# A change to a kernel

A Trainium2 kernel in raw Bass. Each change is traced through the code before it is run; then its result is given, and at the end why.

## The inputs

From the reference program:

~~~python
D_MODEL = 1024
BATCH = 1
SEQ = 1024
DEPTH = 1
DEC_BATCH = 8
DEC_SEQ = 16
PAST_LEN = 1024
CHUNK = 64
WINDOW = 128
HEAD_DIM = 64
N_HEADS_A = D_MODEL // (2 * HEAD_DIM)
N_KV_A = 2
GQA_GROUP = N_HEADS_A // N_KV_A
N_HEADS_B = D_MODEL // (2 * HEAD_DIM)
DK_B = 64
DV_B = 64
Q_A = N_HEADS_A * HEAD_DIM
KV_A = N_KV_A * HEAD_DIM
W_B = N_HEADS_B * DK_B
V_B = N_HEADS_B * DV_B
IN_WIDTH = Q_A + 2 * KV_A + 2 * W_B + 2 * V_B
SPLITS = (Q_A, Q_A + KV_A, Q_A + 2 * KV_A, Q_A + 2 * KV_A + W_B,
          Q_A + 2 * KV_A + 2 * W_B, Q_A + 2 * KV_A + 2 * W_B + V_B)
MIX_WIDTH = Q_A + V_B
N_EXPERTS = 16
N_GROUPS = 4
EXPERTS_PER_GROUP = N_EXPERTS // N_GROUPS
TOP_K = 2
D_EXPERT = D_MODEL // 2
RMS_EPS = 1e-6
NEG_INF = -1e30
kernel_name = 'hymba_swa_sink_hgrn2_grouped_moe_stream_step'
_drawn_inputs = setup_inputs
def setup_inputs(seed: int = 0) -> dict:
    key = jax.random.key(seed)
    ks = jax.random.split(key, 24)
    f32 = jnp.float32
    R = min(WINDOW, PAST_LEN)
    def nrm(k, shape, scale):
        return jax.random.normal(k, shape, f32) * scale
    return {
        'x_prompt': nrm(ks[0], (BATCH, SEQ, D_MODEL), 1.0),
        'x_sample': nrm(ks[1], (DEC_BATCH, DEC_SEQ, D_MODEL), 1.0),
        'cache_k': nrm(ks[2], (DEPTH, DEC_BATCH, R, N_KV_A, HEAD_DIM), 1.0),
        'cache_v': nrm(ks[3], (DEPTH, DEC_BATCH, R, N_KV_A, HEAD_DIM), 1.0),
        'state_hgrn': nrm(ks[4], (DEPTH, DEC_BATCH, N_HEADS_B, DK_B, DV_B), 0.5),
        'c_prompt': nrm(ks[5], (BATCH, D_MODEL), 1.0),
        'c_sample': nrm(ks[6], (DEC_BATCH, D_MODEL), 1.0),
        'w_ada': nrm(ks[7], (DEPTH, D_MODEL, 6 * D_MODEL), 0.5 * D_MODEL ** -0.5),
        'b_ada': nrm(ks[8], (DEPTH, 6 * D_MODEL), 0.02),
        'ln1': 1.0 + nrm(ks[9], (DEPTH, D_MODEL), 0.02),
        'ln2': 1.0 + nrm(ks[10], (DEPTH, D_MODEL), 0.02),
        'w_in': nrm(ks[11], (DEPTH, D_MODEL, IN_WIDTH), D_MODEL ** -0.5),
        'q_norm': 1.0 + nrm(ks[12], (DEPTH, HEAD_DIM), 0.02),
        'k_norm': 1.0 + nrm(ks[13], (DEPTH, HEAD_DIM), 0.02),
        'sinks': nrm(ks[14], (DEPTH, N_HEADS_A), 1.0),
        'lb_param': nrm(ks[15], (DEPTH, N_HEADS_B * DK_B), 0.5),
        'o_norm': 1.0 + nrm(ks[16], (DEPTH, DV_B), 0.02),
        'w_out': nrm(ks[17], (DEPTH, MIX_WIDTH, D_MODEL), MIX_WIDTH ** -0.5),
        'w_router': nrm(ks[18], (D_MODEL, N_EXPERTS), D_MODEL ** -0.5),
        'router_bias': nrm(ks[19], (N_EXPERTS,), 0.01),
        'w_e_gate': nrm(ks[20], (DEPTH, N_EXPERTS, D_MODEL, D_EXPERT), D_MODEL ** -0.5),
        'w_e_up': nrm(ks[21], (DEPTH, N_EXPERTS, D_MODEL, D_EXPERT), D_MODEL ** -0.5),
        'w_e_down': nrm(ks[22], (DEPTH, N_EXPERTS, D_EXPERT, D_MODEL), D_EXPERT ** -0.5),
    }
def setup_inputs(seed=0):
    import zlib
    import numpy as np
    out = dict(_drawn_inputs(seed))
    spreads = {}
    factors = {'ln1': 2.814,
     'q_norm': 22.847,
     'k_norm': 2.798,
     'sinks': 25.248,
     'o_norm': 5.174,
     'cache_v': 4.403,
     'ln2': 6.901,
     'router_bias': 3.51}
    for name, (base, spread) in spreads.items():
        noise = np.random.default_rng([zlib.crc32(name.encode()), seed]).standard_normal(out[name].shape)
        drawn = base * np.exp(spread * noise) if base else spread * noise
        out[name] = __import__('jax').numpy.asarray(drawn.astype(out[name].dtype))
    for name, factor in factors.items():
        out[name] = (out[name] * factor).astype(out[name].dtype)
    return out
~~~

## The kernel

This version passes the check below. Parts that the changes do not touch are left out, as marked.

~~~python
from contextlib import ExitStack
import concourse.bass as bass
from concourse import mybir
F32 = mybir.dt.float32
F32R = mybir.dt.float32r
I32 = mybir.dt.int32
ALU = mybir.AluOpType
ACT = mybir.ActivationFunctionType
AX_X = mybir.AxisListType.X
P = 128
D = 1024
KC = D // P
TP = 8
NT = TP + 1
NB = 8
L = 16
HD = 64
NKV = 2
G = 4
QW = 512
# ... lines 21 to 24 left out
NE = 16
# ... lines 26 to 42 left out
def last_bc(ap, n):
    return ap.to_broadcast(list(ap.shape)[:-1] + [n])
class Chain:
    def __init__(self, eng, sem, base=0, turn=0, per=0):
        self.eng, self.sem, self.base, self.turn, self.per, self.k = eng, sem, base, turn, per, 0
    def __call__(self, ins):
        self.k += 1
        ins.then_inc(self.sem, 1)
        self.eng.wait_ge(self.sem, self.turn * self.per + (self.base + self.k))
    def done(self):
        assert self.k == self.per, (self.k, self.per)
def one(t):
    return slice(t, t + 1) if isinstance(t, int) else bass.ds(t, 1)
def tile_kind(t):
    return one(t // TP)
# ... lines 58 to 65 left out
GROUPS = (("i", CIB, QW), ("f", CFB, QW), ("q", CQB, QW), ("kv", CK, 2 * KW), ("qa", CQ, QW), ("g", CGB, QW))
BY_WEIGHT = ("f", "q")
JOBS = [(g, n) for g, (name, _, _) in enumerate(GROUPS) for n in range(4 * NCH if name in BY_WEIGHT else NT)]
FIRST_JOB = [next(i for i, job in enumerate(JOBS) if job[0] == g) for g in range(len(GROUPS))]
# ... lines 70 to 73 left out
TOK_RING = 3
WR = 32
def early_buffers(b):
    at = b["shared"]
    return (at[:, 0:D].rearrange("p (n w) -> p n w", w=KW), at[:, D:2 * D].rearrange("p (n w) -> p n w", w=KW),
            at[:, 2 * D:4 * D].rearrange("p (a n) -> p a n", a=4), at[:, 4 * D:4 * D + TOK])
def stream_layer(nc, x, cond, cache_k, cache_v, state_in, w_ada, b_ada, ln1, ln2, w_in, q_norm, k_norm,
                 sinks, o_norm, w_out, w_router, router_bias, w_gate, w_up, w_down,
                 y, k_prompt, v_prompt, s_prompt, k_sample, v_sample, s_sample):
    d = dict(
        x=x, w_out=w_out, w_router=w_router, w_gate=w_gate, w_up=w_up, w_down=w_down, y=y,
        mod_rows=nc.dram_tensor("mod_rows_d", (NT, 3 * D), F32).ap(), out_gate=nc.dram_tensor("out_gate_d", (NT, D), F32).ap(),
        feat=nc.dram_tensor("feat_d", (P, 4, 4, ROWS), F32).ap(), tok=nc.dram_tensor("tok_d", (ROWS, TOK), F32).ap(),
        h2=nc.dram_tensor("h2_d", (TABLE, D), F32).ap())
    top = ExitStack()
    with top:
        def sb(ctx, name, shape, dt=F32):
            return ctx.enter_context(nc.sbuf_tensor(name, shape, dt))
        def sem(name):
            return top.enter_context(nc.semaphore(name))
        b = dict(
            psum=top.enter_context(nc.psum_tensor("psum", [P, 8, 512], F32)), ident=sb(top, "ident", [P, P]),
            logit=sb(top, "logit", [P, NT, NE]), list_info=sb(top, "list_info", [1, INFO_W], I32),
            list_row=sb(top, "list_row", [P, SLOTS], I32), list_kind=sb(top, "list_kind", [P, SLOTS], I32),
            list_gate=sb(top, "list_gate", [P, SLOTS]), s_const=sem("s_const"))
        mid = ExitStack()
        with mid:
            b["level_mask"] = sb(mid, "level_mask", [P, len(LEVELS), HD])
            b["shared"] = sb(mid, "shared", [P, 6 * D])
            for name in ("cache_loaded", "cachev_loaded", "feat_in", "tok_in"):
                b[name] = sem(name)
# ... lines 105 to 107 left out
            b["w_out"] = sb(mid, "w_out_raw", [P, KC, D])
            b["w_ol"] = nc.alloc_sbuf_tensor_at("w_ol", [P, KC, D], F32R, offset=low_at)
            b.update(
                mix_p=sb(mid, "mix_p", [P, 2, KC, P]), w_oh=sb(mid, "w_oh", [P, KC, D], F32R),
                w_r=sb(mid, "w_r", [P, KC, WR]), feat0=sb(mid, "feat0", [P, 4, QW]), tok0=sb(mid, "tok0", [P, TOK]),
                feat0_loaded=sem("feat0_loaded"), tok0_loaded=sem("tok0_loaded"))
            sampling(nc, b, d, sinks, state_in, s_sample)
            mixing(nc, b, d, x, sinks, s_prompt)
        b.update(
            w_gu=sb(top, "w_gu", [P, 2, 2, KC, DE]), w_dn=sb(top, "w_dn", [P, 2, DE // P, D]),
            gu_loaded=[sem("gu_loaded0"), sem("gu_loaded1")], dn_loaded=[sem("dn_loaded0"), sem("dn_loaded1")])
        route(nc, b, d, router_bias)
        experts(nc, b, d)
def load_expert(sp, b, d, e, par, after_gu=None, after_dn=None):
    if after_gu:
        sp.wait_ge(*after_gu)
    for j, w in enumerate((d["w_gate"], d["w_up"])):
        sp.dma_start(b["w_gu"][:, par, j, :, :], w[one(e), :, :].rearrange("a (k p) n -> p (a k) n", p=P)).then_inc(b["gu_loaded"][par], 16)
    if after_dn:
        sp.wait_ge(*after_dn)
    sp.dma_start(b["w_dn"][:, par, :, :], d["w_down"][one(e), :, :].rearrange("a (k p) n -> p (a k) n", p=P)).then_inc(b["dn_loaded"][par], 16)
def slope(h):
    return 2.0 ** (-8.0 * (h + 1) / (NKV * G))
def projection(nc, b, d, x, cache_k, cache_v, cond, w_ada, b_ada, ln1, ln2, w_in, q_norm, k_norm, o_norm, k_prompt, v_prompt, k_sample, v_sample):
    psum, ident, level_mask, s_const = b["psum"], b["ident"], b["level_mask"], b["s_const"]
    feat_d, tok_d, mod_rows_d, out_gate_d = d["feat"], d["tok"], d["mod_rows"], d["out_gate"]
    X0, J0, ADA, TURN = 0, 2, 6, 7
    with ExitStack() as ctx:
# ... lines 136 to 138 left out
        def sem(name):
            sems.append(nc.alloc_semaphore("p_" + name))
            return sems[-1]
# ... lines 142 to 147 left out
        x_in, h_tmp = work[:, 0:2 * D].rearrange("p (a n) -> p a n", a=2), work[:, 2 * D:3 * D].rearrange("p (k r) -> p k r", r=P)
# ... lines 149 to 168 left out
        s = {n: sem(n) for n in names}
        x_loaded = [sem(f"x_loaded{i}") for i in range(2)]
        w_loaded = [sem(f"w_loaded{i}") for i in range(2)]
        stage_loaded = [sem(f"stage_loaded{i}") for i in range(STAGES)]
        f_stored = [sem(f"f_stored{i}") for i in range(2)]
        tok_stored = [sem(f"tok_stored{i}") for i in range(TOK_RING)]
# ... lines 175 to 203 left out
        def _(sp):
            def load_w(g):
                _, a, n = GROUPS[g]
# ... lines 207 to 218 left out
            def store_rows():
                sp.wait_ge(s["row_done"], SB + 1)
                for j in range(2):
                    at = slice(j * 512, (j + 1) * 512)
                    for dst, row, half in ((mod_rows_d[:, at], 1, 0), (mod_rows_d[:, D + j * 512:D + (j + 1) * 512], 1, 64),
                                           (mod_rows_d[:, 2 * D + j * 512:2 * D + (j + 1) * 512], 2, 0), (out_gate_d[:, at], 2, 64)):
                        sp.dma_start(dst, mod4[half + 32 * j:half + 32 * j + NT, row, :]).then_inc(s["rows_stored"], 16)
# ... lines 226 to 242 left out
            for n, src in enumerate((q_norm, k_norm)):
                sp.dma_start(norm_w[:, n, :], src.partition_broadcast(P)).then_inc(s["consts_loaded"], 16)
# ... lines 245 to 250 left out
            for n, (g, i) in enumerate(JOBS):
# ... lines 252 to 282 left out
                src = tok[:, tok_use(n) % TOK_RING, :]
                done = tok_stored[tok_use(n) % TOK_RING]
                sp.wait_ge(s["tok_ready"], tok_use(n) + 1)
                if name == "q":
                    c, j = i // NCH, i % NCH
                    sp.dma_start(feat_d[:, QB, c, j * CW:(j + 1) * CW], src[:, 0:CW]).then_inc(done, 16)
                elif name == "kv":
                    sp.dma_start(tok_d[tile_cols(i), TOK_K:TOK], src[:, 0:2 * KW]).then_inc(done, 16)
                    if i >= TP - 1:
                        k_out, v_out = ((k_prompt, v_prompt), (k_sample, v_sample))[i - (TP - 1)]
                        sp.dma_start(k_out, src[:, 0:KW]).then_inc(done, 16)
                        sp.dma_start(v_out, src[:, KW:2 * KW]).then_inc(done, 16)
                else:
                    a = {"i": TOK_I, "qa": TOK_Q, "g": TOK_G}[name]
                    sp.dma_start(tok_d[tile_cols(i), a:a + QW], src).then_inc(done, 16)
# ... lines 298 to 304 left out
        def _(pool):
# ... lines 306 to 319 left out
            for n, (g, i) in enumerate(JOBS):
# ... lines 321 to 326 left out
                elif name == "qa":
                    pool.wait_ge(s["t1_ready"], nth(n, "kv", "qa") + 1)
                    pool.sem_inc(s["waits_alone"], 1)
# ... lines 330 to 343 left out
        def _(pe):
# ... lines 345 to 372 left out
            for n, (g, i) in enumerate(JOBS):
                name, _, width = GROUPS[g]
# ... lines 375 to 404 left out
        def _(act):
# ... lines 406 to 423 left out
            def split(g, part):
# ... lines 425 to 428 left out
                ks = slice(2 * part, 2 * part + 2)
                act.sem_inc(s["waits_alone"], 1)
                a(w_h[:, g % 2, ks, 0:width], w_raw[:, g % 2, ks, 0:width], ACT.Copy).then_inc(s["wh_ready"], 1)
# ... lines 432 to 437 left out
            for n, (g, i) in enumerate(JOBS):
# ... lines 439 to 448 left out
                if name in ("i", "q"):
                    if tok_stores_before(n):
                        act.wait_ge(tok_stored[tok_use(n) % TOK_RING], tok_stores_before(n))
                    act.sem_inc(s["waits_alone"], 1)
# ... lines 453 to 456 left out
                    act.sem_inc(s["act_freed"], 1)
                elif name == "f":
# ... lines 459 to 467 left out
                    act.sem_inc(s["waits_alone"], 1)
# ... lines 469 to 489 left out
        def _(dve):
# ... lines 491 to 501 left out
            def split(g, part):
                width = GROUPS[g][2]
                dve.wait_ge(s["wh_ready"], 4 * g + part + 1)
                ks = slice(2 * part, 2 * part + 2)
                w = w_raw[:, g % 2, ks, 0:width]
                dve.tensor_tensor(w_l[:, g % 2, ks, 0:width], w, w_h[:, g % 2, ks, 0:width].bitcast(F32), ALU.subtract).then_inc(s["wl_ready"], 1)
# ... lines 508 to 546 left out
            for n, (g, i) in enumerate(JOBS):
# ... lines 548 to 552 left out
                elif name == "f":
# ... lines 554 to 567 left out
                    dve.sem_inc(s["dve_freed"], 1)
                elif name in ("kv", "qa"):
# ... lines 570 to 581 left out
                    dve.sem_inc(s["dve_freed"], 1)
                elif name == "g":
# ... lines 584 to 593 left out
                    dve.sem_inc(s["dve_freed"], 1)
# ... lines 595 to 604 left out
OUT_A, OUT_B, M0, M1, M2, M3, PJ0, PJ1 = range(8)
# ... lines 606 to 610 left out
def sampling(nc, b, d, sinks, state_in, s_sample):
    psum, ident, mix_s = b["psum"], b["ident"], b["mix_p"][:, 1, :, :]
    KS = WIN + L
    BP = NB // 2
    FIRST_LEVEL = LEVELS.index(L // 2)
    NL = len(LEVELS) - FIRST_LEVEL
    with ExitStack() as ctx:
# ... lines 618 to 620 left out
        def sem(name):
            sems.append(nc.alloc_semaphore("s_" + name))
            return sems[-1]
        cache_k_sb, cache_v_sb, feat, tok = early_buffers(b)
        v_new = sb("v_new", [L, NB, KW])
        state = sb("state", [P, 4, NB, HD])
# ... lines 627 to 646 left out
        gap = sb("gap", [P, NL, QW])
        k_l = gap
        q_l = sb("q_l", [P, NL, QW // 2])
        pair = sb("pair", [P, 2, 4, P])
# ... lines 651 to 664 left out
        s = {n: sem(n) for n in names}
# ... lines 666 to 672 left out
        def _(sp):
            rows = slice(TP * P, NT * P)
            sp.dma_start(v_new[:, :, :], d["tok"][rows, TOK_V:TOK].rearrange("(n l) w -> l n w", l=L)).then_inc(s["vnew_loaded"], 16)
            sp.dma_start(tok[:, TOK_G:TOK_Q], d["tok"][rows, TOK_G:TOK_Q]).then_inc(s["gate_loaded"], 16)
# ... lines 677 to 689 left out
            sp.dma_start(w_r[:, :, 0:NE], d["w_router"].rearrange("(k p) n -> p k n", p=P)).then_inc(s["operands_in"], 16)
            sp.wait_ge(s["zeros_made"], 1)
            for half in (slice(0, D // 2), slice(D // 2, D)):
                sp.dma_start(d["h2"][ROWS:TABLE, half], zeros[:, :]).then_inc(s["operands_in"], 16)
                sp.dma_start(d["y"][ROWS:TABLE, half], zeros[:, :]).then_inc(s["operands_in"], 16)
            load_feat(sp, d, 0, b["feat0"], b["feat0_loaded"])
            load_tok(sp, d, 0, b["tok0"], b["tok0_loaded"])
            sp.wait_ge(s["state_ready"], 1)
# ... lines 698 to 704 left out
        def _(pool):
# ... lines 706 to 728 left out
        def _(pe):
            def level(i):
# ... lines 731 to 733 left out
                else:
                    pe.wait_ge(s["pair_ready"], i)
# ... lines 736 to 798 left out
            pe.wait_ge(s["pair_ready"], NL)
# ... lines 800 to 826 left out
        def _(act):
# ... lines 828 to 837 left out
            for i in range(NL):
                act.wait_ge(s["gap_ready"], i + 1)
                a(gap[:, i, :], gap[:, i, :], ACT.Exp).then_inc(s["gap_exp"], 1)
            a(exp_b[:, :], cum, ACT.Exp).then_inc(s["expb_ready"], 1)
            act.wait_ge(s["cache_turned"], 1)
            a(cache_t[:, :, :], psum[:, M0:M0 + 2, :].rearrange("p a (n t) -> p (a n) t", t=P), ACT.Copy).then_inc(s["cache_t_ready"], 1)
# ... lines 844 to 855 left out
            a(pc_t[:, :, :], psum[:, M0:M0 + 2, :].rearrange("p a (n t) -> p (a n) t", t=P), ACT.Copy).then_inc(s["pt_ready"], 1)
# ... lines 857 to 871 left out
        def _(dve):
# ... lines 873 to 892 left out
            for i in range(NL):
# ... lines 894 to 896 left out
                dve.tensor_tensor(q_l[:, i, :].rearrange("p (n h) -> p n h", h=h), second(q_b),
                                  second(gap[:, i, :]), ALU.mult).then_inc(s["lv_ready"], 1)
            dve.wait_ge(s["pair_clear"], 1)
            def place(i):
                h = LEVELS[FIRST_LEVEL + i]
                dve.wait_ge(s["lv_mm"], 2 * (i + 1))
                for a in range(2):
                    out = pair[:, a, :, :].rearrange("p e (n two h) -> p e n two h", two=2, h=h)[:, :, :, 1, :]
                    m = bc(b["level_mask"][:, FIRST_LEVEL + i, :].rearrange("p (n h) -> p n h", h=h).bitcast(I32), 1, 4)
                    src = psum[:, PJ0 + a, 0:4 * HD].rearrange("p (e n h) -> p e n h", e=4, h=h)
                    ins = dve.copy_predicated(out, m, src)
                ins.then_inc(s["pair_ready"], 1)
# ... lines 909 to 925 left out
            for kv in range(NKV):
                src = psum[:, M0 + 2 * kv:M0 + 2 * kv + 2, :].rearrange("p a (b n) -> p a b n", b=2)[:, :, :, 0:KS]
# ... lines 928 to 950 left out
            dve.tensor_tensor(new, new, psum[:, M0:M0 + 4, :].rearrange("p c (n v) -> p (c n) v", v=HD), ALU.add).then_inc(s["state_ready"], 1)
# ... lines 952 to 961 left out
def mixing(nc, b, d, x, sinks, s_prompt):
    psum, ident, logit = b["psum"], b["ident"], b["logit"]
    OA, OB, M0, M1, S0, S1, W0, W1 = range(8)
    NL = len(LEVELS)
    GAPS = 3
    NU = NT
    with ExitStack() as ctx:
# ... lines 969 to 971 left out
        def sem(name):
            sems.append(nc.alloc_semaphore("m_" + name))
            return sems[-1]
# ... lines 975 to 994 left out
        gap = sb("gap", [P, GAPS, QW])
        prod, head_cols = sb("prod", [P, QW]), sb("head_cols", [P, 2])
        q_l = sb("q_l", [P, 2, QW // 2])
        pair = sb("pair", [P, 2, 4, P])
        state = sb("state", [P, 4, HD])
# ... lines 1000 to 1006 left out
        s = {n: sem(n) for n in names}
        x_loaded, x2_stored = ([sem(f"{n}{i}") for i in range(2)] for n in ("x_loaded", "x2_stored"))
        feat_loaded, tok_loaded = (b["feat0_loaded"], sem("feat1_loaded")), (b["tok0_loaded"], sem("tok1_loaded"))
# ... lines 1010 to 1013 left out
        def alone(eng):
            eng.sem_inc(s["waits_alone"], 1)
        def tile_of(u):
            return TP if u == 0 else u - 1
        def rows(t):
# ... lines 1019 to 1029 left out
        def _(sp):
# ... lines 1031 to 1040 left out
            def load_x(u):
                if u >= 2:
                    sp.wait_ge(s["x2_ready"], u - 1)
                sp.dma_start(x_in[:, u % 2, :], x[rows(tile_of(u)), :]).then_inc(x_loaded[u % 2], 16)
            def store(u):
                sp.wait_ge(s["x2_ready"], u + 1)
                sp.dma_start(d["y"][rows(tile_of(u)), :], x2[:, u % 2, :]).then_inc(x2_stored[u % 2], 16)
            def store_h2(u):
                sp.wait_ge(s["h2_ready"], u + 1)
                sp.dma_start(d["h2"][rows(tile_of(u)), :], h2[:, :]).then_inc(s["h2_stored"], 16)
            sp.dma_start(sink[:, :], sinks.partition_broadcast(P)).then_inc(s["sinks_loaded"], 16)
            load_x(0)
            for i in range(3):
                sp.dma_start(table[:, i, 0, :], d["mod_rows"][0, i * D:(i + 1) * D].partition_broadcast(P)).then_inc(s["table_loaded"], 16)
                for n in range(NB):
                    sp.dma_start(table[n * L:(n + 1) * L, i, 1, :],
                                 d["mod_rows"][n + 1, i * D:(i + 1) * D].partition_broadcast(L)).then_inc(s["table_loaded"], 16)
# ... lines 1058 to 1067 left out
            sp.wait_ge(s["state_ready"], TP + 1)
            for h in range(2):
                sp.dma_start(s_prompt.rearrange("(c h) k v -> h k c v", h=2)[h], state[h * HD:(h + 1) * HD, :, :]).then_inc(s["stored"], 16)
# ... lines 1071 to 1078 left out
        def _(pool):
            pool.iota(dist[:, 0, :], pattern=[[-1, 2 * P]], base=P, channel_multiplier=1,
                      allow_small_or_imprecise_dtypes=True).then_inc(s["dist_made"], 1)
            def make_gap(t, i):
                n = t * NL + i
                h = LEVELS[i]
                if n >= GAPS:
                    pool.wait_ge(s["lv_mm"], 2 * (n - GAPS + 1))
# ... lines 1087 to 1091 left out
            def widen(t, half):
                pool.wait_ge(s["rec_ready"], 2 * t + half + 1)
# ... lines 1094 to 1097 left out
                pool.tensor_copy(rec_wide[:, 2 * half:2 * half + 2, :, :], bc(by_head, 3, HD)).then_inc(s["wide_ready"], 1)
            for t in range(TP):
# ... lines 1100 to 1106 left out
                pool.tensor_tensor(prod[:, :], fts(t, KB), fts(t, QB), ALU.mult).then_inc(s["prod_ready"], 1)
# ... lines 1108 to 1116 left out
                pool.tensor_tensor(f4(k_d[:, :]), f4(fts(t, EK)), last_bc(f4(fts(t, CUM))[:, :, P - 1:P], P), ALU.add).then_inc(s["kgap_ready"], 1)
# ... lines 1118 to 1130 left out
        def _(pe):
            def turn4(dst, src, done):
                for c in range(4):
                    last = pe.transpose(psum[:, dst, c * P:(c + 1) * P], src[:, c * P:(c + 1) * P], ident[:, :])
                last.then_inc(done, 1)
            def fill(u, k, diagonal_of=None):
# ... lines 1137 to 1140 left out
                for n in range(2):
                    cols = slice(n * 512, (n + 1) * 512)
# ... lines 1143 to 1164 left out
            def turn_logits(u):
                pe.wait_ge(s["part_ready"], u + 1)
                pe.matmul(psum[:, OB, P:P + NE], part_t[:, :], pick_e[:, :], start=True, stop=True).then_inc(s["logit_mm"], 1)
# ... lines 1168 to 1170 left out
            def scores(t, a):
# ... lines 1172 to 1174 left out
                for i in range(2):
                    for kv in range(NKV):
                        r = slice(kv * HD, (kv + 1) * HD)
                        last = pe.matmul(psum[:, S0 + kv, i * 256:i * 256 + 256], q_t[r, 2 * a + i, :], k_t[r, :], start=True, stop=True)
                last.then_inc(s["score_mm"], 1)
            def turn_probs(t, a):
                pe.wait_ge(s["probs_ready"], t * 2 + a + 1)
                for half in range(2):
                    for j in range(4):
                        last = pe.transpose(psum[:, S0 + half, j * P:(j + 1) * P], score[:, j, half * P:(half + 1) * P], ident[:, :])
                last.then_inc(s["probs_turned"], 1)
            def values(t, a):
                pe.wait_ge(s["pt_ready"], t * 2 + a + 1)
                pe.wait_ge(s["v_ready"], t + 1)
                for half in range(2):
                    for kv in range(NKV):
                        n = half * 4 + kv * 2
                        last = pe.matmul(psum[kv * HD:(kv + 1) * HD, OA, a * 256:(a + 1) * 256], v_sb[:, half, kv * HD:(kv + 1) * HD],
                                         p_t[:, n:n + 2, :].rearrange("p i q -> p (i q)"), start=(half == 0), stop=(half == 1))
# ... lines 1194 to 1197 left out
                    last = pe.transpose(psum[:, OB, g * P:(g + 1) * P], rec_wide[:, g, :, :].rearrange("p k d -> p (k d)"), ident[:, :])
                last.then_inc(s["rec_turned"], 1)
            def level(t, i):
                n = t * NL + i
                pe.wait_ge(s["lv_ready"], n + 1)
                if i == 0:
                    pe.wait_ge(s["pair_clear"], t + 1)
                else:
                    pe.wait_ge(s["pair_ready"], n)
                for h in range(8):
                    r = slice((h % 2) * HD, (h % 2 + 1) * HD)
                    c = h // 2
                    last = pe.matmul(psum[:, M0 + h % 2, c * HD:(c + 1) * HD], gap[r, n % GAPS, c * P:(c + 1) * P],
                                     q_l[r, i % 2, c * HD:(c + 1) * HD], start=True, stop=True)
                    if h >= 6:
                        last.then_inc(s["lv_mm"], 1)
            def turn_qk(t):
                pe.wait_ge(tok_loaded[t % 2], 16 * (t // 2 + 1))
                if t:
                    pe.wait_ge(s["pt_ready"], 2 * t)
                qk = toks(t, TOK_Q, QW + KW)
                for c in range(5):
                    last = pe.transpose(psum[:, S0 + c // 4, (c % 4) * P:(c % 4 + 1) * P], qk[:, c * P:(c + 1) * P], ident[:, :])
                last.then_inc(s["qk_turned"], 1)
            def diagonal(t, c):
                if c == 0:
                    pe.wait_ge(s["prod_ready"], t + 1)
                last = pe.matmul(psum[:, M0, 2 * c:2 * c + 2], prod[:, c * P:(c + 1) * P], head_cols[:, :], start=True, stop=True)
                if c == 3:
                    last.then_inc(s["diag_mm"], 1)
            turn_qk(0)
            for c in range(4):
                diagonal(0, c)
            for t in range(TP):
# ... lines 1232 to 1266 left out
                pe.wait_ge(s["kdt_ready"], t + 1)
                turn_rec(t)
                pe.wait_ge(s["pair_ready"], (t + 1) * NL)
                i_b = toks(t, TOK_I, QW)
                for h in range(8):
                    c = h // 2
                    last = pe.matmul(psum[(h % 2) * HD:(h % 2 + 1) * HD, M1, c * HD:(c + 1) * HD],
                                     kd_tok[:, h * HD:(h + 1) * HD], i_b[:, h * HD:(h + 1) * HD], start=True, stop=True)
                last.then_inc(s["state_mm"], 1)
                fill(t, 7, t + 1 if t + 1 < TP else None)
                pe.wait_ge(s["mixa_ready"], t + 1)
                pe.wait_ge(s["qe_ready"], t + 1)
                pe.wait_ge(s["state_ready"], t + 1)
                for h in range(8):
                    c = slice((h // 2) * HD, (h // 2 + 1) * HD)
                    pe.matmul(psum[:, OA + h % 2, c], pair[:, h % 2, h // 2, :], i_b[:, h * HD:(h + 1) * HD],
                              start=(h < 2), stop=False, skip_group_check=True)
                for h in range(8):
                    r = slice((h % 2) * HD, (h % 2 + 1) * HD)
                    c = slice((h // 2) * HD, (h // 2 + 1) * HD)
                    last = pe.matmul(psum[:, OA + h % 2, c], q_e[r, (h // 2) * P:(h // 2 + 1) * P], state[r, h // 2, :],
# ... lines 1288 to 1308 left out
        def _(act):
            a = nc.scalar.activation
            nc.scalar.preload_act_table_set(LN_EXP)
            def probs(t, half):
                act.wait_ge(s["top_ready"], t * 2 + half + 1)
                for j in range(4):
                    a(score[:, j, :], score[:, j, :], ACT.Exp, bias=neg_top[:, j:j + 1], accum_out=den[:, half, j:j + 1])
                act.wait_ge(s["sinkgap_ready"], t * 2 + half + 1)
# ... lines 1317 to 1320 left out
            def gap_exp(t, i):
                n = t * NL + i
                act.wait_ge(s["gap_ready"], n + 1)
                a(gap[:, n % GAPS, :], gap[:, n % GAPS, :], ACT.Exp).then_inc(s["gap_exp"], 1)
            def high(u, half):
                if u:
                    act.wait_ge(s["lhs_used"], 2 * (u - 1) + half + 1)
                    act.wait_ge(s["mixb_ready" if half else "mixa_ready"], u)
                    alone(act)
                a(lhs_h[:, 4 * half:4 * half + 4, :], mixed(u, half), ACT.Copy).then_inc(s["lhs_h_ready"], 1)
# ... lines 1331 to 1365 left out
            for t in range(TP):
                if t:
                    act.wait_ge(s["qe_ready"], t)
                    act.wait_ge(s["state_ready"], t + 1)
# ... lines 1370 to 1416 left out
        def _(dve):
# ... lines 1418 to 1420 left out
            for par in range(2):
                dve.memset(head_cols[0:HD, par:par + 1], 1.0 - par)
                dve.memset(head_cols[HD:P, par:par + 1], float(par))
            dve.memset(eps[:, :], EPS).then_inc(s["eps_made"], 1)
            link(dve.tensor_copy(pick_e[:, :], ident[:, 0:NE]))
            for j in range(1, 4):
                link(dve.tensor_tensor(pick_e[:, :], pick_e[:, :], ident[:, j * WR:j * WR + NE], ALU.add))
# ... lines 1428 to 1434 left out
            dve.memset(state[:, :, :], 0.0).then_inc(s["state_ready"], 1)
            dve.wait_ge(s["state_ready"], 1)
            def rest(u, half):
                dve.wait_ge(s["lhs_h_ready"], 2 * u + half + 1)
                part = slice(4 * half, 4 * half + 4)
                dve.tensor_tensor(lhs_l[:, part, :], mixed(u, half), lhs_h[:, part, :].bitcast(F32), ALU.subtract).then_inc(s["lhs_ready"], 1)
            def decayed(t, i):
# ... lines 1442 to 1446 left out
                dve.tensor_tensor(q_l[:, i % 2, :].rearrange("p (n h) -> p n h", h=h), second(fts(t, QB)),
                                  second(gap[:, n % GAPS, :]), ALU.mult).then_inc(s["lv_ready"], 1)
            def place(t, i):
                h = LEVELS[i]
                dve.wait_ge(s["lv_mm"], 2 * (t * NL + i + 1))
                alone(dve)
                for a in range(2):
                    out = pair[:, a, :, :].rearrange("p e (n two h) -> p e n two h", two=2, h=h)[:, :, :, 1, :]
                    m = bc(b["level_mask"][:, i, :].rearrange("p (n h) -> p n h", h=h).bitcast(I32), 1, 4)
                    src = psum[:, M0 + a, 0:4 * HD].rearrange("p (e n h) -> p e n h", e=4, h=h)
                    last = dve.copy_predicated(out, m, src)
                last.then_inc(s["pair_ready"], 1)
            def by_kv(ap):
                return ap.rearrange("p (k i) -> p k i", k=NKV)
            def tops(t, half):
                dve.wait_ge(s["score_mm"], t * 2 + half + 1)
                for j in range(4):
                    kv, i = j // 2, j % 2
                    ins = dve.scalar_tensor_tensor(out=score[:, j, :], in0=dist[:, min(t, 1), :], scalar=-slope(kv * G + 2 * half + i),
                                                   in1=psum[:, S0 + kv, i * 256:i * 256 + 256], op0=ALU.mult, op1=ALU.add)
                link(ins)
                sinks_of = by_kv(sink[:, :])[:, :, 2 * half:2 * half + 2]
# ... lines 1469 to 1472 left out
            def denominators(t, half):
                dve.wait_ge(s["probs_ready"], t * 2 + half + 1)
# ... lines 1475 to 1477 left out
                link(dve.tensor_tensor(den[:, half, :], den[:, half, :], sink_e[:, :], ALU.add))
                dve.reciprocal(rec[:, half, :], den[:, half, :]).then_inc(s["rec_ready"], 1)
# ... lines 1480 to 1507 left out
            def keep_logits(u):
                dve.wait_ge(s["logit_mm"], u + 1)
                dve.tensor_copy(logit[:, tile_of(u), :], psum[:, OB, P:P + NE]).then_inc(s["logit_ready"], 1)
# ... lines 1511 to 1524 left out
            for t in range(TP):
                decayed(t, 0)
                dve.wait_ge(s["diag_mm"], t + 1)
                if t:
                    dve.wait_ge(s["ob_mm"], 2 * t)
                    alone(dve)
                dve.tensor_tensor(pair[:, :, :, :], last_bc(psum[:, M0, 0:8].rearrange("p (c a) -> p a c", a=2).unsqueeze(3), P),
                                  bc(bc(ident[:, :], 1, 4), 1, 2), ALU.mult).then_inc(s["pair_clear"], 1)
                decayed(t, 1)
                tops(t, 0)
                dve.wait_ge(s["pair_clear"], t + 1)
                place(t, 0)
                if t:
# ... lines 1538 to 1560 left out
                dve.wait_ge(s["rec_kept"], t + 1)
                dve.tensor_tensor(mixed(t + 1, 0), mixed(t + 1, 0), f4(psum[:, OA, :]), ALU.mult).then_inc(s["mixa_ready"], 1)
                rest(t + 1, 0)
                residual(t)
                dve.wait_ge(s["ob_mm"], 2 * t + 2)
                link(dve.tensor_tensor(state[:, :, :], state[:, :, :],
                                       last_bc(f4(exp_b[:, :])[:, :, P - 1:P], HD), ALU.mult))
                dve.tensor_tensor(state[:, :, :], state[:, :, :], psum[:, M1, 0:4 * HD].rearrange("p (c v) -> p c v", v=HD),
                                  ALU.add).then_inc(s["state_ready"], 1)
                dve.wait_ge(s["osq_ready"], t + 1)
                dve.tensor_reduce(o_ss[:, :], o_sq[:, :, :], AX_X, ALU.add).then_inc(s["oss_ready"], 1)
            heads_normed(TP - 1)
            u = NU - 1
            weigh(u - 1)
# ... lines 1575 to 1581 left out
def route(nc, b, d, router_bias):
    psum, ident = b["psum"], b["ident"]
    with ExitStack() as ctx:
        def sb(name, shape, dt=F32):
            return ctx.enter_context(nc.sbuf_tensor("q_" + name, shape, dt))
        def sem(name):
            return ctx.enter_context(nc.semaphore("q_" + name))
        NG4 = NT * NG
        bias = sb("bias", [P, NE])
        aff, sel, tmp = (sb(n, [P, NT, NE]) for n in ("aff", "sel", "tmp"))
# ... lines 1592 to 1595 left out
        pick = sb("pick", [P, 2, NT, NE])
        both = sb("both", [P, NT, NE])
        before_row = sb("before_row", [P, P])
        ones = sb("ones", [P, P])
        tile_sum, before = sb("tile_sum", [P, NT, NE]), sb("before", [P, NT, NE])
        count, n_list, end, first, ones_e = (sb(n, [P, NE]) for n in ("count", "n_list", "end", "first", "ones_e"))
        steps = sb("steps", [P, NT])
        many = sb("many", [P, NE, NT])
        place = sb("place", [P, NT, NE])
        chosen = sb("chosen", [P, 2, NT, NE])
# ... lines 1606 to 1616 left out
        over = sb("over", [P, SLOTS, NE])
# ... lines 1618 to 1620 left out
        names = "bias_loaded pool_made chain nlogit_ready e_ready counted both_ready entries_ready lists_made".split()
        s = {n: sem(n) for n in names}
        block = ctx.enter_context(nc.Block())
        @block.sync
        def _(sp):
            sp.dma_start(bias[:, :], router_bias.partition_broadcast(P)).then_inc(s["bias_loaded"], 16)
            sp.sem_inc(b["gu_loaded"][1], 1)
            sp.sem_inc(b["dn_loaded"][1], 1)
            for e in range(2):
                load_expert(sp, b, d, e, e)
        @block.gpsimd
        def _(pool):
            small = dict(allow_small_or_imprecise_dtypes=True)
# ... lines 1634 to 1647 left out
        def _(act):
# ... lines 1649 to 1651 left out
        def _(pe):
# ... lines 1653 to 1655 left out
            pe.matmul(psum[:, 0, 0:NT * NE], before_row[:, :], flat, start=True, stop=True)
            pe.matmul(psum[:, 1, 0:NT * NE], ones[:, :], flat, start=True, stop=True).then_inc(s["counted"], 1)
# ... lines 1658 to 1663 left out
        def _(dve):
# ... lines 1665 to 1698 left out
            link(dve.tensor_copy(tile_sum[:, :, :].rearrange("p t e -> p (t e)"), psum[:, 1, 0:NT * NE]))
# ... lines 1700 to 1736 left out
            dve.tensor_scalar(b["list_info"][:, LAST:LAST + 1], end[0:1, NE - 1:NE], -1.0, None, ALU.add)
# ... lines 1738 to 1745 left out
def experts(nc, b, d):
    psum, ident = b["psum"], b["ident"]
    KD = DE // P
    FIRST_PART = 5
    with ExitStack() as ctx:
        def sb(name, shape, dt=F32):
            return ctx.enter_context(nc.sbuf_tensor("e_" + name, shape, dt))
        def sem(name):
            return ctx.enter_context(nc.semaphore("e_" + name))
        w_gu, w_dn, gu_loaded, dn_loaded = b["w_gu"], b["w_dn"], b["gu_loaded"], b["dn_loaded"]
        free = sb("work", [P, 8 * D])
        x_g, y_s, gate_g = (free[:, i * 2 * D:(i + 1) * 2 * D].rearrange("p (a n) -> p a n", a=2) for i in range(3))
        y_end = free[:, 6 * D:7 * D]
        w_h = sb("w_h", [P, 2, KC, DE], F32R)
        w_dh = sb("w_dh", [P, 2, KD, D], F32R)
        x_h, x_l = sb("x_h", [P, KC, P], F32R), sb("x_l", [P, KC, P], F32R)
        silu, u = (free[:, 7 * D + i * DE:7 * D + (i + 1) * DE] for i in range(2))
# ... lines 1763 to 1767 left out
        def by_parity(name):
            return [sem(f"{name}{par}") for par in range(2)]
        gathered, gates_in, stored = (by_parity(n) for n in ("gathered", "gates_in", "stored"))
        names = "index_ready waits_alone x_turned xh_ready xl_ready wh_ready wl_ready wdh_ready wdl_ready gu_mm silu_ready u_ready u_turned uh_ready ul_ready dn_mm y_ready end_stored".split()
        s = {n: sem(n) for n in names}
# ... lines 1773 to 1784 left out
        def after(base, t):
            return slice(base + t, base + t + 1) if isinstance(t, int) else bass.ds(t + base, 1)
# ... lines 1787 to 1796 left out
        def _(sp):
            def load(e, par):
                done = sp.value_load(b["list_info"][0:1, bass.ds(e + (SLOTS - 2), 1)], min_val=0, max_val=LISTS)
                load_expert(sp, b, d, e, par, (s["gu_mm"], done + 1), (s["dn_mm"], done + 1))
            with sp.Fori(1, NE // 2) as i:
                load(i * 2, 0)
                load(i * 2 + 1, 1)
            for par in range(2):
                sp.wait_ge(gu_loaded[par], NE * 16 + par)
                sp.wait_ge(dn_loaded[par], NE // 2 * 16 + par)
        @block.gpsimd
        def _(pool):
            def index(now, of, count):
                alone()
                pool.tensor_copy(now[:, :], of).then_inc(s["index_ready"], 1)
                pool.wait_ge(s["index_ready"], count)
            def alone():
                pool.sem_inc(s["waits_alone"], 1)
# ... lines 1815 to 1827 left out
            def step(t, par, i):
                pool.wait_ge(s["x_turned"], t + 1)
                index(from_now[par], b["list_row"][:, one(t + 2)], t * 3 + (5 if is_first(t) else 3))
                fetch(par)
                if not is_first(t):
                    stored_before(pool, t, par, i)
                    index(to_now[1 - par], b["list_row"][:, one(t - 1)], t * 3 + 4)
# ... lines 1835 to 1841 left out
                    index(kind_now[1 - par], b["list_kind"][:, one(t + 1)], t * 3 + 5)
# ... lines 1843 to 1859 left out
        def _(pe):
            pe.sem_inc(s["gu_mm"], 1)
            pe.sem_inc(s["dn_mm"], 1)
            def expert(t):
                return pe.value_load(b["list_info"][0:1, one(t)], min_val=0, max_val=NE - 1)
            def nth_of(t):
                return 0 if is_first(t) else pe.value_load(b["list_info"][0:1, after(NTH - 1, t)], min_val=0, max_val=NE - 1)
# ... lines 1867 to 1871 left out
            def hidden(t):
# ... lines 1873 to 1877 left out
                for k in range(KC):
                    if k % 2 == 0:
                        pe.wait_ge(s["wl_ready"], nth * KC + (k + 2))
                    for j in range(2):
                        wh = w_h[:, j, k, :]
                        wl = w_gu[:, slot, j, k, :].rearrange("p a n -> p (a n)").bitcast(F32R)
# ... lines 1884 to 1887 left out
            def down(t):
# ... lines 1889 to 1892 left out
                for k in range(KD):
                    pe.wait_ge(s["wdl_ready"], nth * KD + (k + 1))
                    for j in range(2):
                        cols = slice(j * 512, (j + 1) * 512)
# ... lines 1897 to 1916 left out
        @block.scalar
        def _(act):
            act.sem_inc(s["y_ready"], 1)
            def keep_x(t):
                act.wait_ge(s["x_turned"], t + 1)
                nc.scalar.activation(x_h[:, :, :], psum[:, 2:4, :].rearrange("p a (k r) -> p (a k) r", r=P), ACT.Copy).then_inc(s["xh_ready"], 1)
            def weights_in(e):
                act.wait_ge(gu_loaded[0], (e // 2 + 1) * 32)
                act.wait_ge(gu_loaded[1], (e + 1) // 2 * 32 + 1)
            def split_gu(e, ks):
                for k in ks:
                    act.sem_inc(s["waits_alone"], 1)
                    nc.scalar.activation(w_h[:, :, k, :], part(w_gu, bass.ds(e % 2, 1), k), ACT.Copy).then_inc(s["wh_ready"], 1)
            def split_dn(e, t):
                act.wait_ge(dn_loaded[0], (e // 2 + 1) * 16)
                act.wait_ge(dn_loaded[1], (e + 1) // 2 * 16 + 1)
                act.sem_inc(s["waits_alone"], 1)
                act.wait_ge(s["dn_mm"], t + 1)
                for k in range(KD):
                    act.sem_inc(s["waits_alone"], 1)
                    slot = bass.ds(e % 2, 1)
                    nc.scalar.activation(row_of(w_dh, slot, k), row_of(w_dn, slot, k), ACT.Copy).then_inc(s["wdh_ready"], 1)
            def keep_u(t):
                act.wait_ge(s["u_turned"], t + 1)
                if not is_first(t):
                    act.wait_ge(s["dn_mm"], t + 1)
                nc.scalar.activation(u_h[:, :, :], psum[:, 4, :].rearrange("p (k r) -> p k r", r=P), ACT.Copy).then_inc(s["uh_ready"], 1)
            e0 = act.value_load(b["list_info"][0:1, 0:1], min_val=0, max_val=NE - 1)
            weights_in(e0)
            split_gu(e0, range(0, FIRST_PART))
            keep_x(0)
            split_gu(e0, range(FIRST_PART, KC))
            split_dn(e0, 0)
            def step(t, par, i):
                e = act.value_load(b["list_info"][0:1, after(SPLIT, t)], min_val=0, max_val=NE - 1)
                if not is_first(t):
                    act.wait_ge(s["u_ready"], t)
                act.wait_ge(s["gu_mm"], t + 2)
                nc.scalar.activation(silu[:, :], psum[:, 0, :], ACT.Silu).then_inc(s["silu_ready"], 1)
                keep_x(t + 1)
                with act.If(e > 0):
                    weights_in(e)
                    split_gu(e, range(KC))
                    keep_u(t)
                    split_dn(e, t)
                with act.Else():
                    keep_u(t)
            steps(act, step)
        @block.vector
        def _(dve):
            def gated(out, t, gates):
                n = lambda ap: ap.rearrange("p (a n) -> p a n", a=2)
                dve.scalar_tensor_tensor(out=n(out), in0=psum[:, 5:7, :], scalar=b["list_gate"][:, one(t)], in1=n(gates),
# ... lines 1970 to 1974 left out
            def split_gu(e, nth, ks):
                for k in ks:
                    dve.wait_ge(s["wh_ready"], nth * KC + (k + 1))
                    w = part(w_gu, bass.ds(e % 2, 1), k)
# ... lines 1979 to 1985 left out
            e0 = dve.value_load(b["list_info"][0:1, 0:1], min_val=0, max_val=NE - 1)
            split_gu(e0, 0, range(0, FIRST_PART))
            rest_of_x(0)
            split_gu(e0, 0, range(FIRST_PART, KC))
            split_dn(e0, 0)
            def step(t, par, i):
                e = dve.value_load(b["list_info"][0:1, after(SPLIT, t)], min_val=0, max_val=NE - 1)
                nth = dve.value_load(b["list_info"][0:1, after(NTH, t)], min_val=0, max_val=NE - 1)
# ... lines 1994 to 2018 left out
_OUTS = [(TABLE, D), (P, KW), (P, KW), (8, HD, HD), (P, KW), (P, KW), (NB, 8, HD, HD)]
def kernel(**inputs):
# ... lines 2021 to 2025 left out
    arrays = {
        "x": np.concatenate([a["x_prompt"].reshape(-1, D), a["x_sample"].reshape(-1, D), np.zeros((P, D), np.float32)]),
# ... lines 2028 to 2040 left out
    y, kp, vp, sp, ks, vs, ss = (r[f"out_{i}"] for i in range(len(_OUTS)))
# ... lines 2042 to 2044 left out
~~~

## The check

Each version is built for the chip and then run in the instruction-level simulator with its race detector on. The run must end, and the outputs must be finite and agree with the reference within bounds. A version can fail by a data race, a semaphore race, a deadlock, NaN or inf, wrong values, a read of memory that it has not written, or a refusal by the build. The simulator fills memory that was never written with NaN and refuses most reads of bytes that still belong to an earlier tile. The race detector takes semaphore waits and drains, with what follows from them, as order. Queue order serves between TensorE's matmuls and transposes, except in the row-tile case below; on another engine it does not order a compute instruction's write after an earlier compute instruction's read, whatever the distance. It also counts as data races, when nothing orders them, two engines on one PSUM bank and 32-partition quadrant, reads included; two matmuls from different row tiles of one tiling mode into one bank and quadrant; and two Pool instructions in which different Q7 cores both read or both write the same 16 partitions, the cores being counted from each operand's start partition. A wait on an engine's compute instruction covers its earlier compute instructions. Most reads of SBUF or PSUM bytes last written under another tensor's name are refused, padding included.

## Change 1, to the kernel above

~~~diff
--- before.py
+++ after.py
@@ -1201,13 +1201,19 @@
                 n = t * NL + i
                 pe.wait_ge(s["lv_ready"], n + 1)
                 if i == 0:
+                    if t:
+                        pe.wait_ge(s["pair_ready"], n)
+                elif i == 1:
                     pe.wait_ge(s["pair_clear"], t + 1)
+                    if t:
+                        pe.wait_ge(s["state_ready"], t + 1)
                 else:
-                    pe.wait_ge(s["pair_ready"], n)
+                    pe.wait_ge(s["pair_ready"], n - 1)
                 for h in range(8):
                     r = slice((h % 2) * HD, (h % 2 + 1) * HD)
                     c = h // 2
-                    last = pe.matmul(psum[:, M0 + h % 2, c * HD:(c + 1) * HD], gap[r, n % GAPS, c * P:(c + 1) * P],
+                    col = (i % 2) * 256 + c * HD
+                    last = pe.matmul(psum[:, M0 + h % 2, col:col + HD], gap[r, n % GAPS, c * P:(c + 1) * P],
                                      q_l[r, i % 2, c * HD:(c + 1) * HD], start=True, stop=True)
                     if h >= 6:
                         last.then_inc(s["lv_mm"], 1)
@@ -1222,7 +1228,7 @@
             def diagonal(t, c):
                 if c == 0:
                     pe.wait_ge(s["prod_ready"], t + 1)
-                last = pe.matmul(psum[:, M0, 2 * c:2 * c + 2], prod[:, c * P:(c + 1) * P], head_cols[:, :], start=True, stop=True)
+                last = pe.matmul(psum[:, M0, 256 + 2 * c:258 + 2 * c], prod[:, c * P:(c + 1) * P], head_cols[:, :], start=True, stop=True)
                 if c == 3:
                     last.then_inc(s["diag_mm"], 1)
             turn_qk(0)
@@ -1270,7 +1276,7 @@
                 i_b = toks(t, TOK_I, QW)
                 for h in range(8):
                     c = h // 2
-                    last = pe.matmul(psum[(h % 2) * HD:(h % 2 + 1) * HD, M1, c * HD:(c + 1) * HD],
+                    last = pe.matmul(psum[(h % 2) * HD:(h % 2 + 1) * HD, M1, 256 + c * HD:256 + (c + 1) * HD],
                                      kd_tok[:, h * HD:(h + 1) * HD], i_b[:, h * HD:(h + 1) * HD], start=True, stop=True)
                 last.then_inc(s["state_mm"], 1)
                 fill(t, 7, t + 1 if t + 1 < TP else None)
@@ -1453,7 +1459,7 @@
                 for a in range(2):
                     out = pair[:, a, :, :].rearrange("p e (n two h) -> p e n two h", two=2, h=h)[:, :, :, 1, :]
                     m = bc(b["level_mask"][:, i, :].rearrange("p (n h) -> p n h", h=h).bitcast(I32), 1, 4)
-                    src = psum[:, M0 + a, 0:4 * HD].rearrange("p (e n h) -> p e n h", e=4, h=h)
+                    src = psum[:, M0 + a, (i % 2) * 256:(i % 2 + 1) * 256].rearrange("p (e n h) -> p e n h", e=4, h=h)
                     last = dve.copy_predicated(out, m, src)
                 last.then_inc(s["pair_ready"], 1)
             def by_kv(ap):
@@ -1528,7 +1534,7 @@
                 if t:
                     dve.wait_ge(s["ob_mm"], 2 * t)
                     alone(dve)
-                dve.tensor_tensor(pair[:, :, :, :], last_bc(psum[:, M0, 0:8].rearrange("p (c a) -> p a c", a=2).unsqueeze(3), P),
+                dve.tensor_tensor(pair[:, :, :, :], last_bc(psum[:, M0, 256:264].rearrange("p (c a) -> p a c", a=2).unsqueeze(3), P),
                                   bc(bc(ident[:, :], 1, 4), 1, 2), ALU.mult).then_inc(s["pair_clear"], 1)
                 decayed(t, 1)
                 tops(t, 0)
@@ -1565,7 +1571,7 @@
                 dve.wait_ge(s["ob_mm"], 2 * t + 2)
                 link(dve.tensor_tensor(state[:, :, :], state[:, :, :],
                                        last_bc(f4(exp_b[:, :])[:, :, P - 1:P], HD), ALU.mult))
-                dve.tensor_tensor(state[:, :, :], state[:, :, :], psum[:, M1, 0:4 * HD].rearrange("p (c v) -> p c v", v=HD),
+                dve.tensor_tensor(state[:, :, :], state[:, :, :], psum[:, M1, 256:512].rearrange("p (c v) -> p c v", v=HD),
                                   ALU.add).then_inc(s["state_ready"], 1)
                 dve.wait_ge(s["osq_ready"], t + 1)
                 dve.tensor_reduce(o_ss[:, :], o_sq[:, :, :], AX_X, ALU.add).then_inc(s["oss_ready"], 1)
~~~

### Trace

1. The diff, hunk by hunk.
 - PE `level`: the entry waits change. `i == 0` loses `pair_clear` and gains `pair_ready >= n` for t > 0. `i == 1` waits for `pair_clear >= t + 1`, plus `state_ready` for t > 0. Later levels wait for `pair_ready >= n - 1` instead of `n`. The output column becomes `(i % 2) * 256 + c * HD` in banks M0 and M1.
 - PE `diagonal`: output moves from columns 0:8 to 256:264 of M0.
 - PE state product: output moves to columns 256:512 of M1.
 - DVE `place`: the source is the half of M0/M1 picked by `i % 2`.
 - DVE pair initialisation: reads M0 columns 256:264.
 - DVE state update: reads M1 columns 256:512.
 No buffer, semaphore or tile is added.

2. Bounds and legality. `OA, OB, M0, M1, S0, S1, W0, W1 = range(8)` gives M0 = 2 and M1 = 3, and `psum` is [P, 8, 512] in F32, so one index is one 2 KiB bank. For odd i, c = 3: col = 256 + 192 = 448, and 448 + 64 = 512, inside the bank. The diagonal for c = 3 writes 262:264. The state product for h = 7 writes 448:512. The `place` source is 256 wide and splits as e = 4 by 64. Each matmul's output stays in one bank, and the engines and memories are unchanged. No bound is crossed.

3. Do the values match? Diagonal writes 256 + 2c for c = 0..3, which is 256:264, the range that the pair initialisation reads. Level 0 writes 0:256 and `place(t, 0)` reads `(0 % 2) * 256 = 0` to 256. Level 1 writes and `place(t, 1)` reads 256:512. State writes and reads 256:512 of M1. All these matmuls have `start=True, stop=True`, so nothing accumulates across them; the bits that `start` clears over the whole bank cost the other half no data, since the Trainium skill's PSUM page says that bits, not data, are cleared. Byte agreement closes.

4. Are the two halves protected from being overwritten too early? Level 1 overwrites columns 256:264 that the pair initialisation reads; it waits for `pair_clear >= t + 1`, which that initialisation raises. Level 2 (n = t*NL + 2) overwrites 0:256 and waits for `pair_ready >= t*NL + 1`, raised by `place(t, 0)`, its reader. Level 3 waits for `t*NL + 2`, raised by `place(t, 1)`. Column-wise the double buffering is consistent.

5. The halves share a bank, though. The PSUM page of the Trainium skill states that two engines on the same bank and 32-partition quadrant collide even on disjoint columns, and the check counts this as a data race. So does any changed wait allow PE to write M0 or M1 while DVE reads the other half?

6. Trip t = 0, level 0. PE issues `diagonal(0, c)` before the loop; the last raises `diag_mm` to 1. DVE issues `decayed(0, 0)`, whose last instruction carries `.then_inc(s["lv_ready"], 1)`, so lv_ready = 1. DVE then does `dve.wait_ge(s["diag_mm"], t + 1)`, and reads `psum[:, M0, 256:264]` into `pair`, raising `pair_clear` to 1. PE's `level(0, 0)` waits for `lv_ready >= 0 + 1` and, since t is 0, nothing more: `if t:` guards the new wait. Its h = 0 matmul writes `psum[:, M0, 0:64]` on all 128 partitions.
 The wait on lv_ready covers DVE's instructions up to `decayed(0, 0)`, and the initialisation comes after that. In the other direction the initialisation waits for `diag_mm`, raised before `level(0, 0)`. So the printed lines order neither access before the other. Before the change, `pe.wait_ge(s["pair_clear"], t + 1)` at `i == 0` did so.

7. A middle trip, t = 3, level 0. The waits are `lv_ready >= 3*NL + 1` and `pair_ready >= 3*NL`. The latter is the last `place` of tile 2, earlier than the initialisation of tile 3. DVE's `ob_mm >= 6` wait belongs to tile 2's output products. The same pair of accesses to M0 stays unordered. The last trip, t = 7, has the same form: pair_ready 7*NL and pair_clear 8 not awaited.

8. Does the state update of tile t-1, which reads M1, also meet `level(t, 0)`? On the DVE queue that update precedes `decayed(t, 0)`, and PE waits for that one's `lv_ready`; a wait on an engine's compute instruction covers its earlier compute instructions. This pair is ordered.

9. Level 1 against `place(0, 0)`. `place(0, 0)` waits for `lv_mm >= 2`, raised by level 0's h = 6 and h = 7, then reads `psum[:, M0 + a, 0:256]` for a = 0 and 1. `level(0, 1)` waits for `lv_ready >= 2` and `pair_clear >= 1`. DVE issues `decayed(t, 1)`, which raises lv_ready to 2, and `tops(t, 0)` before `place(t, 0)`, so neither wait covers the place. PE writes M0 and M1 columns 256:512 with no order to the place's reads. The former wait `pair_ready >= n` (1) held level 1 until the place ended.

10. Level 2 against `place(0, 1)`: `pair_ready >= 1` covers only `place(0, 0)`. Whether `lv_ready >= 3` covers `place(0, 1)` depends on where `decayed(0, 2)` is issued, in lines left out. Not needed.

11. The PE loop's lines 1232 to 1266, between the levels, are left out. A wait there on a later DVE instruction could order one of these pairs by accident. Steps 6 and 9 need two such covers, one between `decayed(t, 0)` and level 0 and one between `decayed(t, 1)` and level 1; the printed helpers `scores`, `turn_qk` and `diagonal` show none that follows those DVE reads. `place(t, 0)` itself must follow level 0 through `lv_mm`, so it cannot supply the cover for level 0.

12. Row tiles: even h use partitions 0-63 and write M0, odd h use 64-127 and write M1, unchanged, so the row tiles still hold separate banks. The first full-row writer of M1, the state product, follows `pair_ready >= (t + 1) * NL`, which covers every level. No new collision there.

13. Deadlock: `pair_ready >= n` at level 0 of tile t needs the places of tile t-1, whose own `lv_mm` wait is for their own levels. `state_ready >= t + 1` at level 1 is raised in tile t-1's DVE body. Every new wait points backwards; no cycle arises from the printed lines.

14. Weighing: values, bounds and waits agree, but the overlap that the change creates lies inside one bank. The first meeting is the PE write of `level(0, 0)` into M0 against DVE's read of M0 columns 256:264; the next is `level(0, 1)` against `place(0, 0)` in M0 and M1. The forecast is a PSUM bank conflict reported as a data race, with the left-out PE lines as the only reservation.

Verdict before the run: it fails with a data race (chance of passing: 4 in 100).

### Result

The version failed with a data race.

~~~text
PsumBankConflict: PSUM bank conflict (core 0): DVE READ(psum) and the earlier PE WRITE(psum) both use PSUM bank 2, partitions 0-31, and nothing orders them: the earlier instruction is PE instruction #1865 and engine DVE is only synchronized with PE instructions through #1854.
Prior Instruction I-4392 :  PE Matmult wait:S[m_lv_ready]>=1 out=[dt.float32@psum_set+1024:[[4096, 128], [1, 64]]] in=[dt.float32@m_q_l_set:[[512, 64], [1, 64]], dt.float32@m_gap_set:[[1536, 64], [1, 128]]] start_tensor_calc=True stop_tensor_calc=True tile_size=(64, 128) tile_position=(0, 0) 
Current Instruction I-7026 : DVE TensorTensor wait:S[m_diag_mm]>=1 out=[dt.float32@m_pair_set:[[1024, 128], [1, 1024]]] in=[dt.float32@psum_set+1280:[[4096, 128], [1, 2], [2, 4], [0, 128]], dt.float32@ident_set:[[128, 128], [0, 2], [0, 4], [1, 128]]] op=AluOpType.mult  update:S[m_pair_clear]++1
~~~

## Why change 1 failed

Another version passed the same check. Against the failing version (the hunks that bear on the fault; 8 others are left out):

~~~diff
--- before.py
+++ after.py
@@ -1201,19 +1203,13 @@
                 n = t * NL + i
                 pe.wait_ge(s["lv_ready"], n + 1)
                 if i == 0:
-                    if t:
-                        pe.wait_ge(s["pair_ready"], n)
-                elif i == 1:
                     pe.wait_ge(s["pair_clear"], t + 1)
-                    if t:
-                        pe.wait_ge(s["state_ready"], t + 1)
                 else:
-                    pe.wait_ge(s["pair_ready"], n - 1)
+                    pe.wait_ge(s["pair_ready"], n)
                 for h in range(8):
                     r = slice((h % 2) * HD, (h % 2 + 1) * HD)
                     c = h // 2
-                    col = (i % 2) * 256 + c * HD
-                    last = pe.matmul(psum[:, M0 + h % 2, col:col + HD], gap[r, n % GAPS, c * P:(c + 1) * P],
+                    last = pe.matmul(psum[:, M0 + h % 2, c * HD:(c + 1) * HD], gap[r, n % GAPS, c * P:(c + 1) * P],
                                      q_l[r, i % 2, c * HD:(c + 1) * HD], start=True, stop=True)
                     if h >= 6:
                         last.then_inc(s["lv_mm"], 1)
@@ -1228,7 +1224,7 @@
             def diagonal(t, c):
                 if c == 0:
                     pe.wait_ge(s["prod_ready"], t + 1)
-                last = pe.matmul(psum[:, M0, 256 + 2 * c:258 + 2 * c], prod[:, c * P:(c + 1) * P], head_cols[:, :], start=True, stop=True)
+                last = pe.matmul(psum[:, M0, 2 * c:2 * c + 2], prod[:, c * P:(c + 1) * P], head_cols[:, :], start=True, stop=True)
                 if c == 3:
                     last.then_inc(s["diag_mm"], 1)
             turn_qk(0)
@@ -1459,7 +1455,7 @@
                 for a in range(2):
                     out = pair[:, a, :, :].rearrange("p e (n two h) -> p e n two h", two=2, h=h)[:, :, :, 1, :]
                     m = bc(b["level_mask"][:, i, :].rearrange("p (n h) -> p n h", h=h).bitcast(I32), 1, 4)
-                    src = psum[:, M0 + a, (i % 2) * 256:(i % 2 + 1) * 256].rearrange("p (e n h) -> p e n h", e=4, h=h)
+                    src = psum[:, M0 + a, 0:4 * HD].rearrange("p (e n h) -> p e n h", e=4, h=h)
                     last = dve.copy_predicated(out, m, src)
                 last.then_inc(s["pair_ready"], 1)
             def by_kv(ap):
@@ -1534,7 +1530,7 @@
                 if t:
                     dve.wait_ge(s["ob_mm"], 2 * t)
                     alone(dve)
-                dve.tensor_tensor(pair[:, :, :, :], last_bc(psum[:, M0, 256:264].rearrange("p (c a) -> p a c", a=2).unsqueeze(3), P),
+                dve.tensor_tensor(pair[:, :, :, :], last_bc(psum[:, M0, 0:8].rearrange("p (c a) -> p a c", a=2).unsqueeze(3), P),
                                   bc(bc(ident[:, :], 1, 4), 1, 2), ALU.mult).then_inc(s["pair_clear"], 1)
                 decayed(t, 1)
                 tops(t, 0)
~~~

At `i == 0` the change replaced `pe.wait_ge(s["pair_clear"], t + 1)` by a `pair_ready` wait that `if t:` skips in tile 0. `level(0, 0)` then waits only for `lv_ready >= 1`, which `decayed(0, 0)` raises before DVE issues the `pair` initialisation. That initialisation waits for `diag_mm >= 1`, raised before the level. Neither access is therefore ordered after the other.

The message names this pair. I-4392 writes at `psum_set+1024`, which is bank 1024/512 = 2, column 0. I-7026 reads at `psum_set+1280`, which is column 256 of the same bank. DVE is synchronized with PE through #1854, and the write is #1865. Separate columns do not help: the check's rule counts bank and 32-partition quadrant, and the PSUM page says disjoint columns still collide.

The repair puts the `pair_clear` wait back at `i == 0` and `pair_ready >= n` at later levels. These hold PE until DVE has read, so they cure the fault. The columns return to one half as well, which the conflict itself does not need. The 8 other hunks are not printed, so nothing is claimed of them here.

A run on a chip could go wrong if the two overlap (not run): the PSUM page reports `PSUM_COLLISION` and wrong data for colliding reads.

The trace in hindsight. The forecast was right. Step 6 decided it: it names the initialisation against the h = 0 matmul of `level(0, 0)`, the pair in the message. Step 11 rests partly on left-out lines: the entry of `scores` is not printed, so its waits could not be excluded there. The message settles that doubt for level 0. Step 12's "first full-row writer of M1" also rests on the left-out part of the PE loop. Step 9's second conflict, `level(0, 1)` against `place(0, 0)`, is likely but the run does not show it. The passing version does not have it, because level 1 again waits for `pair_ready >= 1`.

To carry over. When a PSUM buffer is split into two column halves and waits are relaxed to match, check each TensorE write against each VectorE read by bank and 32-partition quadrant, since disjoint columns of one bank still collide.
